# A change to a kernel

A Trainium2 kernel in Tile. Each change is traced through the code before it is run; then its result is given, and at the end why.

## The inputs

From the reference program:

~~~python
D_MODEL = 1024
BATCH = 1
SEQ = 1024
DEPTH = 1
DEC_BATCH = 8
DEC_SEQ = 1
PAST_LEN = 4096
PAGE_SIZE = 128
N_HEADS_A = 8
HEAD_DIM_A = 64
D_ATTN = N_HEADS_A * HEAD_DIM_A
DILATED_PATTERNS = ((128, 1), (512, 4), (2048, 16))
MAX_WINDOW = 2048
NUM_BUCKETS = 32
MAX_DISTANCE = 2048
N_HEADS_B = 16
HEAD_DIM_B = 64
D_INNER = N_HEADS_B * HEAD_DIM_B
N_SSM_GROUPS = 2
HEADS_PER_GROUP = N_HEADS_B // N_SSM_GROUPS
D_STATE = 128
CONV_WIDTH = 4
SSD_CHUNK = 128
D_XBC = D_INNER + 2 * N_SSM_GROUPS * D_STATE
D_MIX = D_ATTN + D_INNER
D_IN_PROJ = 3 * D_ATTN + D_INNER + D_XBC + N_HEADS_B
N_MEM = 256
N_HEADS_X = 4
HEAD_DIM_X = D_MODEL // N_HEADS_X
D_FF = ((8 * D_MODEL // 3 + 127) // 128) * 128
EPS = 1e-6
NEG_INF = -1e30
kernel_name = "hymba_dilated_ssd_macaron_step"
~~~

The reference program's inputs, by name, type and shape:

~~~text
x_prompt: float32 [1, 1024, 1024]
x_sample: float32 [8, 1, 1024]
cache_win_k: float32 [1, 8, 2048, 8, 64]
cache_win_v: float32 [1, 8, 2048, 8, 64]
cache_conv: float32 [1, 8, 3, 1536]
state_ssm: float32 [1, 8, 16, 64, 128]
cache_mem_k: float32 [1, 8, 256, 4, 256]
cache_mem_v: float32 [1, 8, 256, 4, 256]
mem_prompt: float32 [1, 256, 1024]
rel_bias: float32 [32, 8]
g_ffn1: float32 [1, 1024]
w1_gate: float32 [1, 1024, 2816]
w1_up: float32 [1, 1024, 2816]
w1_down: float32 [1, 2816, 1024]
g_mix: float32 [1, 1024]
w_in: float32 [1, 1024, 4112]
conv_w: float32 [1, 4, 1536]
conv_b: float32 [1, 1536]
dt_bias: float32 [1, 16]
a_log: float32 [1, 16]
d_skip: float32 [1, 16]
g_ssm: float32 [1, 1024]
w_out: float32 [1, 1536, 1024]
g_mem: float32 [1, 1024]
w_ck: float32 [1, 1024, 1024]
w_cv: float32 [1, 1024, 1024]
g_cross: float32 [1, 1024]
w_cq: float32 [1, 1024, 1024]
w_co: float32 [1, 1024, 1024]
g_ffn2: float32 [1, 1024]
w2_gate: float32 [1, 1024, 2816]
w2_up: float32 [1, 1024, 2816]
w2_down: float32 [1, 2816, 1024]
g_final: float32 [1024]
~~~

## The kernel

This version passes the check below. Parts that the changes do not touch are left out, as marked.

~~~python
import math
from contextlib import ExitStack, nullcontext
import numpy as np
import concourse.bass as bass
import concourse.tile as tile
from concourse import mybir
from concourse._compat import with_exitstack
F32 = mybir.dt.float32
F32R = mybir.dt.float32r
I32 = mybir.dt.int32
AF = mybir.ActivationFunctionType
OP = mybir.AluOpType
# ... lines 13 to 16 left out
T = SEQ + NDEC
DM = 1024
DFF = 2816
KD = DM // 128
EPS = 1e-6
NEG = -1e30
TGS = ((0, 344), (344, 344), (688, 344))
NTT = SEQ // 128
PA = 388
GR = ((0, PA), (PA, PA), (2 * PA, T - 2 * PA))
# ... lines 27 to 29 left out
FACTOR_ENG = "PPPPDDPPPPPPDP"
SQUARE_ENG = "DAAAAAADAAA"
WEIGHT_DVE = "0600075424654875"
ROWS = ("g_ffn1", "g_mix", "g_cross", "g_ffn2", "g_mem", "g_ssm", "conv_b", "conv_w", "g_final")
# ... lines 34 to 38 left out
def _shape_constants():
# ... lines 40 to 43 left out
    one = (np.arange(32)[:, None] == _bucket(d)[None]) & (c > 0)[None]
# ... lines 45 to 48 left out
    hot[:32] = np.concatenate([one, oned], 1)
    hot[32:, :RP] = lnc
    row = np.arange(128)
    heads = ((row % 8)[:, None] == (np.arange(512) // 64)[None]) & (row % 32 < 16)[:, None]
    tok = np.where(row % 32 < 16, row % 32 // 8 * 4 + row // 32, -1)
    tokens = np.stack([tok, row // 8], 1)[:, :, None] == np.arange(8)
# ... lines 55 to 58 left out
def tile_step(ctx, tc, a, o):
# ... lines 60 to 67 left out
    st = {}
    def phase(es, side="left", **pools):
        for key, bufs in pools.items():
            st["n"] = st.get("n", 0) + 1
            st[key] = es.enter_context(tc.tile_pool(name=f"{key}{st['n']}", bufs=bufs, side=side, reuse_waits="tile"))
# ... lines 73 to 75 left out
        tag, bufs = (("x1", 4), ("x1", 4), ("x2", 2), ("x3", 2))[k // 2]
# ... lines 77 to 83 left out
    sq_, acc_, g1_, u1_ = ring("tu", 4, PA), ring("ts", 3, PA), ring("tg", 2, PA), ring("tv", 2, 344)
    ip = sq_(128).bitcast(I32)
    nc.gpsimd.iota(ip, pattern=[[1, 128]], base=0, channel_multiplier=-1)
    ident = cp.tile([128, 128], F32, name="ident")
    nc.vector.tensor_scalar(ident, ip, 0.0, None, op0=OP.is_equal)
    triu = cp.tile([128, 128], F32, name="triu")
    nc.vector.tensor_scalar(triu, ip, 0.0, None, op0=OP.is_ge)
    one_d = cp.tile([128, 1], F32, name="one_d")
    nc.vector.memset(one_d, 1.0 / DM)
    one_g = cp.tile([128, 1], F32, name="one_g")
    nc.vector.memset(one_g, 1.0 / 512)
# ... lines 95 to 97 left out
    def PT(name="pt"):
        return pp.tile([128, 4, 128], F32, name=name, tag="t", bufs=2)
    def PO(name="po"):
        return pp.tile([128, 512], F32, name=name, tag="o", bufs=1)
    pair = ExitStack()
    def banks(shape, bufs):
        pair.close()
        st["n"] = st.get("n", 0) + 1
        st["pair"] = pair.enter_context(tc.tile_pool(name=f"pair{st['n']}", bufs=bufs, space=PSUM, reuse_waits="tile"))
        st["shape"], st["bufs"] = shape, bufs
# ... lines 108 to 110 left out
    banks((128, 512), 2)
    flat = lambda p: p.rearrange("p a b -> p (a b)")
    cols = {name: i * 8 for i, name in enumerate(ROWS[:6])}
    cols["g_final"] = 108
    vin = sq_(128)[:116]
    nc.scalar.dma_start(vin, a["rows"])
    gv = cp.tile([128, 116], F32, name="gv")
    pv = PT("pv")
    nc.tensor.transpose(pv[:, 0, :116], vin, ident[:116, :116])
# ... lines 120 to 123 left out
    def rstd(out, ms):
        pn, n = out.shape
        v, y, w = (cp.tile([128, 12], F32, name=nm, tag=nm, bufs=4)[:pn, :n] for nm in ("rs_v", "rs_y", "rs_w"))
        nc.vector.tensor_scalar(v, ms, EPS, None, op0=OP.add)
        nc.vector.tensor_scalar(w.bitcast(I32), v.bitcast(I32), 1, None, op0=OP.logical_shift_right)
        nc.vector.tensor_scalar(y.bitcast(I32), w.bitcast(I32), -1.0, float(0x5f3759df), op0=OP.mult, op1=OP.add)
        for i in range(3):
# ... lines 131 to 137 stand in the diff
        pf = flat(PT("prow"))
        for j in range(parts):
            q = min(j * w, n - w)
# ... lines 141 to 150 stand in the diff
    def norm(g, **kw):
        return {"g": g, "xh": [A(f"xh{k}") for k in range(KD)], "xl": [A(f"xl{k}") for k in range(KD)], **kw}
    def nstat(N, x, k, ti, eng=nc.gpsimd):
        t0, n = N["groups"][ti]
        s = slice(t0, t0 + n)
        acc = N["acc"][ti]
        q = N["sq"](n) if k else acc
        nc.scalar.activation(q, x[k][:, s], AF.Square)
# ... lines 159 to 165 stand in the diff
        nc.vector.scalar_tensor_tensor(l, x[k][:, s], g, h.bitcast(F32), op0=OP.mult, op1=OP.subtract)
    def wt(name, dt):
        return wp.tile([128, 1024], dt, name=name, tag="w", bufs=4)
    def wload(src, dve=0, dst=None):
        raw = wp.tile([128, 1040], F32, name="wr", tag="wr", bufs=2)
# ... lines 171 to 175 left out
        hi, lo = dst or (wt(nm, F32R) for nm in ("wh", "wl"))
        nc.scalar.copy(hi[:, :w], raw[:, :w])
# ... lines 178 to 192 left out
    P0, P1, R = (slice(t0, t0 + n) for t0, n in GR)
    NR = GR[2][1]
    MATS = ("B11", "B21", "B22", "T2", "T3", "T1", "T4")
    def pair_of(q, name, n):
        return tuple(q.tile([128, n], F32R, name=name + i) for i in "hl")
    def put(dst, src, eng):
        nc.scalar.copy(dst[0], src)
        eng.tensor_sub(dst[1], src, dst[0].bitcast(F32))
    def factors(es, side, F, names):
        phase(es, side, fr=1)
        for nm in names:
            n, w = (KD, NR) if nm == "R" else (KD // 2, PA)
            F[nm] = [pair_of(st["fr"], f"{nm}{k}", w) for k in range(n)]
# ... lines 206 to 232 stand in the diff
            normed(b, x, g, r, k, R)
            put(F["R"][k], b, nc.gpsimd if k % 2 else nc.vector)
    SUMS = {"S1": ("A21", "A22", OP.add), "S2": ("S1", "A11", OP.subtract), "S3": ("A11", "A21", OP.subtract),
            "S4": ("A12", "S2", OP.subtract)}
    def two(n):
        t = wt("fw", F32R)
        return t[:, :n], t[:, n:2 * n]
    def split(hl, src, like=lambda t: t):
        hi, lo = like(hl[0]), like(hl[1])
        st["turn"] = not st.get("turn")
        nc.scalar.copy(hi, src)
        (nc.vector if st["turn"] else nc.gpsimd).tensor_sub(lo, src, hi.bitcast(F32))
# ... lines 245 to 249 left out
    def three(ps, w, j, v, start, stop):
        js = slice(j * 128, (j + 1) * 128)
        for i, (l, m) in enumerate(((w[0], v[0]), (w[0], v[1]), (w[1], v[0]))):
            nc.tensor.matmul(ps, l[:, js], m, start=bool(start and not i), stop=bool(stop and i == 2), skip_group_check=True)
    ORDER = (("A11", 0, "B11", True), ("S2", 1, "T2", False), ("A12", 0, "B21", False), ("S3", 1, "T3", False),
# ... lines 255 to 261 stand in the diff
            if not m:
                return wt("fs", F32)
            if not held:
                held.append(rp.tile([128, T], F32, name="fs", tag="r"))
            return held[0]
        sets = [[PD("fb") for _ in range(3)] + [PO("fb")], [flat(PT("fb")) for _ in range(2)] + [PS("fb"), PS("fb")]]
        cut = lambda p: p[:, :2 * NR].rearrange("p (i t) -> p i t", t=NR)
        sets = [([p[:, :PA] for p in q[:3]], cut(q[3])) for q in sets]
        for bk, _ in sets:
            h = F["B11"][0][0]
            nc.tensor.matmul(bk[1], h[:, :128], h, start=True, stop=True, skip_group_check=True)
        def bank_set():
            st["set"] = not st.get("set")
            return sets[st["set"]]
# ... lines 276 to 280 left out
        def gate_up(m):
            q = m % 2
            g_, u_ = raw_(cols_of(wg, m * 128)), raw_(cols_of(wu, m * 128))
# ... lines 284 to 294 left out
            def rest(name, w):
                i = name in ("A21", "A22")
                first, last = name in ("A11", "A22"), name in ("A12", "A21")
                for j in range(4):
                    three(rb[:, int(i)], w, j, F["R"][j + (4 if name in ("A12", "A22") else 0)], first and j == 0, last and j == 3)
            def rest_end():
# ... lines 301 to 303 left out
                put(Hd["R"][q], hr, nc.vector)
            def evac(name):
                if name == "A11":
                    nc.scalar.copy(b2, b1)
                elif name == "S2":
                    e["U2"] = acc_(PA)
                    nc.scalar.copy(e["U2"], b2)
                elif name == "A12":
                    e["g0"] = g1_(PA)
                    nc.scalar.activation(e["g0"], b1, AF.Silu)
                elif name == "S3":
                    e["U3"] = acc_(PA)
                    nc.scalar.copy(e["U3"], b2)
                elif name == "S1":
                    e["u1"] = sq_(PA)
                    nc.vector.tensor_add(e["u1"], b3, e["U3"])
                elif name == "S4":
                    g1, u1 = g1_(PA), e["u1"]
# ... lines 322 to 324 left out
                    if Hd["plain"]:
                        put(Hd["B22" if q else "B12"], u1, nc.vector)
                    elif q:
                        b12, t1 = Hd["b"]
                        nc.vector.tensor_sub(t1, u1, t1)
                        put(Hd["T2"], t1, nc.vector)
                        put(Hd["B22"], u1, nc.gpsimd)
                        nc.vector.tensor_sub(b12, u1, b12)
                        put(Hd["T3"], b12, nc.gpsimd)
                elif name == "A22":
                    u0, u1 = sq_(PA), e["u1"]
                    nc.vector.scalar_tensor_tensor(u0, b2, 0.5, e["g0"], op0=OP.mult, op1=OP.mult)
                    put(Hd["B21" if q else "B11"], u0, nc.vector)
                    if Hd["plain"]:
                        pass
                    elif q:
                        t2 = Hd["b"][1]
                        nc.vector.tensor_sub(u0, u0, t2)
                        put(Hd["T4"], u0, nc.gpsimd)
                    else:
                        nc.vector.tensor_sub(u0, u1, u0)
                        put(Hd["T1"], u0, nc.gpsimd)
                        Hd["b"] = (u1, u0)
            late = m == 0
            early = {}
            for name, b, f, first in ORDER:
                if late and name == "A21":
# ... lines 352 to 354 left out
                w = early.pop(name, None) or mat(name)
                if f:
                    for j in range(4):
                        three(bk[b], w, j, F[f][j], first and j == 0, j == 3)
                if f:
                    evac(name)
# ... lines 361 to 366 stand in the diff
        def down(m0):
            ra, rb_ = (raw_(wd[m * 128:(m + 1) * 128]) for m in (m0, m0 + 1))
            sums = sums_of(1)
            twice = lambda t: t.rearrange("p (i c) -> p i c", i=2)
            for c in range(2):
# ... lines 372 to 379 left out
                def need(name):
# ... lines 381 to 384 left out
                    elif name in ("A12", "A22"):
                        pair(("A12", "A22"), wb)
                    else:
                        i = 0 if name in ("S1", "S2") else 2
                        for j, nm in enumerate((("S1", "S2"), ("S3", "S4"))[i // 2]):
                            add_up(nm, t, sums[:, (i + j) * 256:(i + j + 1) * 256])
                        pair(("S1", "S2") if i == 0 else ("S3", "S4"), sums[:, i * 256:(i + 2) * 256])
                U = []
                for u in range(2):
                    bk, r2 = bank_set()
                    U.append({"b": bk, "x": (x[2 * c + u], x[2 * c + u + 4]), "r": r2, "j": u})
                def evac(name, e):
                    b1, b2, b3 = e["b"]
                    xa, xb = e["x"]
                    add = nc.vector.tensor_add
                    if name == "A11":
                        nc.scalar.copy(b2, b1)
                    elif name == "S2":
                        add(xa[:, P1], xa[:, P1], b2)
                    elif name == "A12":
                        add(xa[:, P0], xa[:, P0], b1)
                    elif name == "S3":
                        add(xb[:, P1], xb[:, P1], b2)
                    elif name == "S1":
                        add(xb[:, P1], xb[:, P1], b3)
                    elif name == "S4":
                        add(xa[:, P1], xa[:, P1], b3)
                    elif name == "A22":
                        add(xb[:, P0], xb[:, P0], b2)
                def evac_r(name, e):
# ... lines 415 to 417 left out
                    elif name == "A22":
# ... lines 419 to 431 left out
        def down_last(m0):
            W = {}
            for i in range(2):
                t = raw_(wd[(m0 + i) * 128:(m0 + i + 1) * 128])
                for h, raw in enumerate((t[:, :512], t[:, 512:])):
                    W[i, h] = tuple(st["lw"].tile([128, 512], F32R, name=f"lw{j}", tag=f"lw{j}", bufs=4) for j in "hl")
                    put(W[i, h], raw, nc.gpsimd)
            for ti, (t0, n) in enumerate(GR):
                s = slice(t0, t0 + n)
                V = Hd["R"] if ti == 2 else (Hd[("B11", "B12")[ti]], Hd[("B21", "B22")[ti]])
                for b in range(KD):
# ... lines 443 to 445 left out
                    fin(b, ti)
        last = DFF // 128 - 2
        for m in range(0, DFF // 128, 2):
            for nm in MATS if m < last else ("B11", "B12", "B21", "B22"):
                Hd[nm] = tuple(hid(nm + i, F32R) for i in "hl")
            Hd["R"] = [tuple(st["fh"].tile([128, NR], F32R, name="hR" + i, tag="hR", bufs=4) for i in "hl") for _ in range(2)]
            Hd["plain"] = m == last
            for i in range(2):
                with nullcontext():
                    gate_up(m + i)
                if mid:
                    mid(m + i)
# ... lines 458 to 460 left out
            else:
                turn()
# ... lines 463 to 480 left out
    ph, pr_, sv, sx = ExitStack(), ExitStack(), ExitStack(), ExitStack()
    phase(sv, su=1)
    su = st["tp"] = st["su"]
    F = factors(pr_, "right", {}, MATS[:3] + ("R",))
    phase(sx, "right", sx=1)
    x = [X(k, f"x{k}") for k in range(KD)]
    r = rp.tile([128, T], F32, name="r", tag="r")
    msq, rc = (cp.tile([128, 11], F32, name=nm) for nm in ("msq", "rc"))
# ... lines 489 to 497 left out
    def w_next(i):
        if i < KD:
# ... lines 500 to 567 left out
    def x_in(t0, t1):
        s = slice(t0 * 128, min(t1 * 128, T))
        w = s.stop - s.start
        tiles = [(t, xin[t].shape[0], xin[t]) for t in range(t0, t1)]
        for k in range(KD):
            p = PO("px") if k % 3 == 1 else PS("px")
            for j, (t, n, xt) in enumerate(tiles):
                nc.tensor.transpose(p[:, j * 128:j * 128 + n], xt[:n, k * 128:(k + 1) * 128], ident[:n, :n])
            if k % 2:
                nc.scalar.copy(x[k][:, s], p[:, :w])
            else:
                nc.vector.tensor_copy(x[k][:, s], p[:, :w])
    def prep(k):
        ts = [sq_(PA) for _ in range(4)] if k % 2 else [acc_(PA), acc_(PA), acc_(PA), g1_(PA)]
        b11, b12, b21, b22 = ts
        for b, i, s in ((b11, k, P0), (b12, k, P1), (b21, k + 4, P0), (b22, k + 4, P1)):
            normed(b, x, "g_ffn1", r, i, s)
        eng = lambda i: nc.vector if FACTOR_ENG[i + 7 * (k % 2)] == "D" else nc.gpsimd
        put(F["B11"][k], b11, eng(0))
        put(F["B21"][k], b21, eng(1))
        nc.vector.tensor_sub(b11, b12, b11)
        put(F["B22"][k], b22, eng(2))
        nc.vector.tensor_sub(b12, b22, b12)
        nc.vector.tensor_sub(b22, b22, b11)
        put(F["T1"][k], b11, eng(3))
        put(F["T2"][k], b22, eng(4))
        nc.vector.tensor_sub(b21, b21, b22)
        put(F["T3"][k], b12, eng(5))
        put(F["T4"][k], b21, eng(6))
# ... lines 597 to 606 left out
    nc.vector.tensor_copy(relb[:, 8:].rearrange("k (b h) -> k b h", h=8), relb[:, None, :8].to_broadcast([40, 8, 8]))
    def bias_in(i):
# ... lines 609 to 612 left out
        def rest():
            p = flat(PT("prb"))
            nc.tensor.matmul(p[:nr, :n], wm, hot, start=True, stop=True)
            rb = stage()[:nr, :n]
            nc.scalar.copy(rb, p[:nr, :n])
# ... lines 618 to 621 left out
    for e in START:
# ... lines 623 to 625 left out
        elif e == "t":
            mem_t()
        elif e == "l":
# ... lines 629 to 631 left out
        elif e == "w":
            w_next(nw)
            nw += 1
        elif e == "h":
            bs.append(bias_in(nb))
            nb += 1
        elif e == "b":
            bs.pop(0)()
        elif e == "x":
            x_in(*groups.pop(0))
        elif e == "R":
            rows_in()
        elif e == "f":
            sx.close()
            factors(pr_, "right", F, MATS[3:])
        elif e == "k":
            mem_k(nk)
            nk += 1
        elif e == "v":
# ... lines 651 to 654 left out
        elif e in "0123":
            prep(int(e))
        elif e == "r":
            prep_r(F, x, "g_ffn1", r)
    taps_in()
    sv.close()
    phase(ph, fh=1)
    def mid1(m):
        if m == 3:
            with tc.issue_after(st["load"]):
                nc.sync.dma_start(o[10][0, :, 0:2], a["cache_conv"][0, :, 1:3])
        if m >= 4 and m % 2 == 0 and m < 20:
            h = m // 2 - 2
            with tc.issue_after(st["load"]):
                nc.sync.dma_start(u_scr[h], r_scr[h:h + 1].broadcast_to([128, RP]))
    mx0, lx = ExitStack(), ExitStack()
    M = {}
    def turn1():
        pr_.close()
        phase(mx0, "right", ap=1)
        phase(lx, lw=1)
        M.update(norm("g_mix", **stats(GR, sq_, g1_)))
    def fin1(b, ti):
        t0, n = GR[ti]
        nsplit(M, x, b, slice(t0, t0 + n))
        nstat(M, x, b, ti)
        if ti == 2:
            nc.sync.dma_start(x_scr[b * 128:(b + 1) * 128], x[b])
    ffn(x, F, a["w1_gate"][0], a["w1_up"][0], a["w1_down"][0], fin1, turn1, mid1)
    lx.close()
    ph.close()
    w_in = a["w_in"][0]
    mx = ExitStack()
    hx = ExitStack()
    phase(hx, hp=3)
    phase(mx, mp=1)
    mp = st["tp"] = st["mp"]
# ... lines 692 to 699 stand in the diff
            p = banks[ti] if banks else PD(name)
            dense(p[:, :n], [(blk(W, k), (N["xh"][k][:, s], N["xl"][k][:, s])) for k in range(KD)])
            evac(p[:, :n], s, n)
            if not ti:
                flush()
    r = M["r"]
    def qkv(hp):
        tag = "hb" if hp % 2 else "ha"
        q32, k32, v32 = (H(tag, nm)[:, :T] for nm in ("q32", "k32", "v32"))
# ... lines 709 to 713 left out
        pd8 = PT("pd8")
        for i, v in enumerate((q32, k32, v32)):
            nc.tensor.transpose(pd8[:8, i], v[:, SEQ:T], ident)
        for i, n in ((0, 2), (2, 1)):
            c8 = acc_()[:8, :n * 128]
            nc.vector.tensor_copy(c8, flat(pd8)[:8, i * 128:(i + n) * 128])
# ... lines 720 to 723 left out
    def conv_block(m):
# ... lines 725 to 729 left out
        def ev(p, s, n):
# ... lines 731 to 735 left out
            nc.scalar.copy(tail, raw[:, SEQ:SEQ + 11])
            cv = tq.tile([128, SEQ], F32, name="cv", tag="cv", bufs=1)
            nc.scalar.activation(cv, raw[:, 3:3 + SEQ], AF.Identity, scale=hw(3), bias=hv[:, gg, 0, mi:mi + 1])
            for i in range(3):
                nc.vector.scalar_tensor_tensor(cv, raw[:, i:i + SEQ], hw(i), cv, op0=OP.mult, op1=OP.add)
            th = raw[:, 3:3 + SEQ]
            nc.scalar.activation(th, cv, AF.Tanh)
            nc.vector.scalar_tensor_tensor(cv, th, 1.0, cv, op0=OP.add, op1=OP.mult)
            nc.sync.dma_start(xbc_scr[m * 128:(m + 1) * 128], cv)
            def rows():
                q = PD("pcv")
                nc.tensor.transpose(q[:11, :128], tail, ident)
                cvo = tq.tile([16, 128], F32, name="cvo", tag="cvo", bufs=1)[:11]
                nc.scalar.copy(cvo, q[:11, :128])
                nc.sync.dma_start(o[4][0, 0][:, m * 128:(m + 1) * 128], cvo[0:3])
                nc.sync.dma_start(o[10][0, :, 2, m * 128:(m + 1) * 128], cvo[3:11])
            late.append(rows)
        proj(M, W, ev, "pxbc")
    def z_block(m, tag=sq_):
        W = wload(cols_of(w_in, 1536 + m * 128))
        def ev(p, s, n):
# ... lines 757 to 759 left out
            nc.vector.scalar_tensor_tensor(th, th, 1.0, p, op0=OP.add, op1=OP.mult)
# ... lines 761 to 763 left out
    phase(pre, pq=1)
    pq = st["pq"]
    wdt = pq.tile([128, KD, 16], F32, name="wdt")
    nc.sync.dma_start(wdt, cols_of(w_in, 4096, 16))
    wdg = pq.tile([128, KD, 32], F32, name="wdg")
    nc.vector.memset(wdg, 0.0)
    for k in range(KD):
# ... lines 771 to 782 left out
    nc.vector.tensor_reduce(fold, ident.rearrange("p (i h) -> p h i", h=16), mybir.AxisListType.X, OP.add)
    for t0, n in TGS:
        s = slice(t0, t0 + n)
        p = PD("pdt")
        for k in range(KD):
# ... lines 788 to 790 left out
    pdt = flat(PT("pdtt"))
# ... lines 792 to 797 left out
    bc9 = lambda t: t[:, None, :].to_broadcast([128, 9, 16])
# ... lines 799 to 804 left out
    nc.vector.tensor_scalar(u_, e_, 2.0, None, op0=OP.add)
# ... lines 806 to 809 left out
    for m in range(17, 1, -2):
        nc.vector.scalar_tensor_tensor(w_, w_, 1.0 / m, u_, op0=OP.add, op1=OP.mult)
    nc.vector.scalar_tensor_tensor(w_, w_, 1.0, e_, op0=OP.add, op1=OP.mult)
    nc.vector.tensor_scalar(dtk, dtk, 0.0, None, op0=OP.max)
    nc.vector.scalar_tensor_tensor(dtk, w_, 2.0, dtk, op0=OP.mult, op1=OP.add)
# ... lines 815 to 818 left out
    pc = PT("pcs")
# ... lines 820 to 828 left out
    p = PT("pdd")
    nc.tensor.transpose(p[:32, 0, :8], dd, ident[:8, :8])
# ... lines 831 to 839 left out
    at = ExitStack()
    phase(at, tq=1)
    tq = st["tq"]
    SL = lambda name, bufs, dt=F32: tq.tile([128, 1024], dt, name=name, tag=name, bufs=bufs)
    def attention(hp, q32, k32, v32):
# ... lines 845 to 860 left out
        for e in range(2):
# ... lines 862 to 875 left out
            for b in range(NTT):
# ... lines 877 to 885 left out
                nm = tmp("nm", shape=(128, 1), bufs=4)
# ... lines 887 to 930 left out
    phase(sp_, sp=1)
# ... lines 932 to 986 left out
    p = PT("pgs")
    nc.tensor.transpose(p[:8, 0, :64], gs, ident[:64, :64])
# ... lines 989 to 1004 left out
    def pod_end():
# ... lines 1006 to 1009 left out
        p = PT("pod2")
# ... lines 1011 to 1026 left out
    b64 = lambda t, n=8: t[:, :, None].to_broadcast([128, n, 64])
    b128 = lambda t: t[:, None, :].to_broadcast([128, 8, 128])
    v8 = lambda t, n: t.rearrange("p (h n) -> p h n", n=n)
    def ssd(g, c):
# ... lines 1031 to 1048 left out
        p = PT("pcb")
        nc.tensor.matmul(p[:, 0], B[:, ck], C[:, ck], start=True, stop=True)
        nc.tensor.transpose(p[:, 1], B[:, ck], ident)
# ... lines 1052 to 1054 left out
        nc.scalar.copy(btk, p[:, 1])
# ... lines 1056 to 1058 left out
        p = PT("pxt")
        for j in range(4):
            nc.tensor.transpose(p[:, j], xc[4 * g + j][:, ck], ident)
        pst = PS("pst")
        xd = []
        for u in range(2):
            h4 = slice(g * 8 + u * 4, g * 8 + u * 4 + 4)
            xdt = g1_(256)
            nc.vector.tensor_mul(v8(xdt, 64), v8(flat(p)[:, u * 256:(u + 1) * 256], 64), b64(dtk[:, c, h4], 4))
# ... lines 1068 to 1070 left out
            xd.append(xdt)
        py = PO("py")
# ... lines 1073 to 1080 left out
        for j in range(4):
            m = 4 * g + j
            nc.vector.scalar_tensor_tensor(xc[m][:, ck], xc[m][:, ck], dsk[:, m:m + 1], py[:, j * 128:(j + 1) * 128],
                                           op0=OP.mult, op1=OP.add)
# ... lines 1085 to 1088 left out
        else:
            nc.scalar.copy(hn, pst)
        hst[g] = hn
    def state_out(g):
        p = PT("phs")
        for j in range(4):
            nc.tensor.transpose(p[:, j], hst[g][:, j * 128:(j + 1) * 128], ident)
        sg = sp.tile([128, 1024], F32, name="hsg", tag="E", bufs=2)[:, :512].rearrange("p (j n) -> p j n", n=128)
        nc.scalar.copy(sg, p)
        st["late"] = nc.sync.dma_start(o[5][0, 0, g * 8:g * 8 + 8].rearrange("(j e) p n -> (e p) j n", e=2), sg).ins
    def gate(g, ti):
# ... lines 1100 to 1102 left out
        for u in range(2):
            zt = (sp.tile([128, 1024], F32, name="zt", tag="E", bufs=2) if g and ti == 2 else H("ha", "zt"))[:, :2 * n].rearrange("p (j t) -> p j t", t=n)
            m = 4 * g + 2 * u
            nc.sync.dma_start(zt, z_scr[m * 128:(m + 2) * 128, s].rearrange("(j p) t -> p j t", p=128))
            for j in range(2):
                e = nc.vector if g and j else nc.gpsimd
                e.tensor_mul(xc[m + j][:, s], xc[m + j][:, s], zt[:, j])
                nc.scalar.activation(zt[:, j], xc[m + j][:, s], AF.Square)
            zs.append(zt)
# ... lines 1112 to 1118 stand in the diff
        for m in range(4 * g, 4 * g + 4):
            nc.scalar.activation(yh[m][:, s], xc[m][:, s], AF.Copy, scale=gain("g_ssm", m))
            nc.vector.scalar_tensor_tensor(yl[m][:, s], xc[m][:, s], gain("g_ssm", m), yh[m][:, s].bitcast(F32),
                                           op0=OP.mult, op1=OP.subtract)
    cct = mp.tile([128, 6, NDEC, 3], F32, name="cct")
# ... lines 1124 to 1126 left out
    def dec_conv(g):
# ... lines 1128 to 1131 left out
        pf = flat(PT("pcc"))
        for m in range(6):
            nc.tensor.transpose(pf[:, m * 24:(m + 1) * 24], cc_[:, m * 128:(m + 1) * 128], ident[:24, :24])
        nc.vector.tensor_copy(cct.rearrange("p m b i -> p (m b i)"), pf[:, :144])
        wb = lambda i: hv[:, g, i, :, None].to_broadcast([128, 6, NDEC])
# ... lines 1137 to 1143 left out
        nc.vector.scalar_tensor_tensor(xd, ct, 1.0, xd, op0=OP.add, op1=OP.mult)
        nc.vector.tensor_mul(dtx[g], xd[:, 0:4], ddb[:, 0, g * 4:g * 4 + 4])
        p = PT("pbc")
        for j in range(2):
            nc.tensor.transpose(p[:8, j], xd[:, 4 + j], ident)
        bcT = sq_()[:8, :256]
        nc.vector.tensor_copy(bcT, flat(p)[:8, :256])
        nc.sync.dma_start(bc_scr[g], bcT)
    def dec_ssm(g, b0):
        sv = H("hb", "sv")[:, :1024].rearrange("p (b j n) -> p b j n", b=2, n=128)
        hs = slice(g * 8, g * 8 + 8)
        for u in range(2):
            b = b0 + u
            nc.sync.dma_start(sv[:, u], a["state_ssm"][0, b, hs].rearrange("(j e) p n -> (e p) j n", e=2))
            bb = acc_()[:, :256]
# ... lines 1159 to 1164 left out
            nc.vector.tensor_mul(t1, sv[:, u], bb[:, None, 128:].to_broadcast([128, 4, 128]))
            nc.vector.tensor_reduce(yd[g][:, :, b], t1, mybir.AxisListType.X, OP.add)
            nc.sync.dma_start(o[11][0, b, hs].rearrange("(j e) p n -> (e p) j n", e=2), sv[:, u])
    def dec_out(g):
        nc.vector.tensor_mul(dtx[g], xcd[:, g, 0:4], dsk[:, g * 4:g * 4 + 4, None].to_broadcast([128, 4, NDEC]))
# ... lines 1170 to 1177 left out
    def wout_o(mp):
        for i, W in enumerate(w_out2(0, mp)):
            rows = slice((2 * mp + i) * 128, (2 * mp + i + 1) * 128)
            for t0, n in TGS:
                s = slice(t0, t0 + n)
                t_ = sq_()
# ... lines 1184 to 1188 left out
    def wout_a(mp):
        for i, W in enumerate(w_out2(1, mp)):
# ... lines 1191 to 1193 left out
            for t0, n in TGS:
# ... lines 1195 to 1197 left out
                t_ = sq_()
                nc.vector.tensor_mul(t_, p[:, :n], rg[0][:, s])
                nc.gpsimd.tensor_add(x[m][:, s], x[m][:, s], t_)
    yh, yl, rg = [None] * 8, [None] * 8, [None] * 2
# ... lines 1202 to 1220 left out
    rg[0] = sp.tile([128, T], F32, name="rg0", tag="bc4", bufs=4)
    big = lambda nm: sp.tile([128, T], F32R, name=nm, tag="bc4", bufs=4)
    rg[1] = big("rg1").bitcast(F32)
    gates = {0: (0, 0), 1: (0, 1), 2: (0, 2), 5: (1, 0), 7: (1, 1)}
    for c in range(NTT):
        ssd(1, c)
        flush()
# ... lines 1228 to 1233 left out
        if c == 1:
            oh, ol = [], []
            for k in range(4):
# ... lines 1237 to 1239 left out
                nc.scalar.copy(h_, ot)
                nc.vector.tensor_sub(l_, ot, h_.bitcast(F32))
                oh.append(h_)
                ol.append(l_)
        if c > 1 and c % 2:
            wout_o(c // 2 - 1)
        if c == 3:
            for m in range(4):
                yh[m], yl[m] = A(f"yh{m}"), A(f"yl{m}")
# ... lines 1249 to 1254 stand in the diff
    wout_o(3)
    for mp_ in range(2):
        wout_a(mp_)
    for m in range(4, 8):
        yh[m], yl[m] = (H(tag, nm, F32R)[:, :T] if m < 7 else big(nm) for nm, tag in (("yh", "ha"), ("yl", "hb")))
# ... lines 1260 to 1265 stand in the diff
        wout_a(mp_)
    N = norm("g_cross", **stats(TGS, acc_, sq_))
    for m in range(KD):
        W = wload(w_out[1024:].rearrange("(k p) n -> p k n", p=128)[:, :, m * 128:(m + 1) * 128])
        for ti, (t0, n) in enumerate(TGS):
# ... lines 1271 to 1273 left out
            t_ = sq_()
            nc.vector.tensor_mul(t_, p[:, :n], rg[1][:, s])
            nc.vector.tensor_add(x[m][:, s], x[m][:, s], t_)
            nstat(N, x, m, ti)
        nc.sync.dma_start(x2_scr[m * 128:(m + 1) * 128], x[m])
    for ti in range(3):
        for m in range(KD):
            nsplit(N, x, m, slice(TGS[ti][0], sum(TGS[ti])))
    sp_.close()
    mx.close()
    w_cq, w_co = a["w_cq"][0], a["w_co"][0]
    r = N["r"]
    cc = ExitStack()
    phase(cc, cq=1)
    cq = st["tp"] = st["cq"]
    banks((128, 512), 1)
    acts = [None] * KD
# ... lines 1291 to 1294 left out
    nc.vector.tensor_reduce(fold, ident.rearrange("p (g j) -> p j g", j=32)[:, :8], mybir.AxisListType.X, OP.add)
    def cross_q(h):
        q32[h] = [H(tag, "q32")[:, :T] for tag in ("ha", "hb")]
        cqd = cq.tile([8, 256], F32, name="cqd", tag="cqd", bufs=2)
        for d in range(2):
# ... lines 1300 to 1303 left out
            proj(N, W, ev, "pcq", [PS("pcq"), st["pair"].tile([128, 512], F32, name="pcq", tag="q", bufs=1), PO("pcq")] if h + 1 == d else None)
            def rows(d=d, q=q):
                p8 = PD("pq8")
                nc.tensor.transpose(p8[:8, :128], q[:, SEQ:T], ident)
# ... lines 1308 to 1310 left out
            late.append(rows)
        if h == 3:
            flush()
    def cross_dec(h):
# ... lines 1315 to 1319 left out
        for b0 in (0, 4):
            qb = cq.tile([128, 4, 256], F32, name="cqb", tag="cqb", bufs=1)
            nc.sync.dma_start(qb, bass.AP(tensor=cq_scr.tensor, offset=cq_scr[h, b0].offset, ap=[[0, 128], [1, 1024]]))
            for mt in range(2):
                kt = cached(a["cache_mem_k"], b0, mt)
                for b in range(4):
                    nc.vector.tensor_tensor_reduce(kt[:, b], kt[:, b], qb[:, b], 1.0, 0.0, OP.mult, OP.add,
                                                   sc[:, mt, b0 + b:b0 + b + 1])
        p = st["pair"].tile([128, 4, 128], F32, name="pcs2", tag="q", bufs=1)
        for mt in range(2):
            nc.tensor.transpose(p[:8, mt], sc[:, mt], ident)
        S8 = cq.tile([8, 256], F32, name="S8", tag="S8", bufs=1)
        nm8 = tmp("nm8", shape=(8, 2), bufs=2)
        pf = flat(p)[:8, :256]
        nc.vector.tensor_reduce(nm8[:, 0:1], pf, mybir.AxisListType.X, OP.max)
        nc.vector.tensor_scalar(nm8[:, 0:1], nm8[:, 0:1], -1.0, None, op0=OP.mult)
        nc.scalar.activation(S8, pf, AF.Exp, bias=nm8[:, 0:1], accum_out=nm8[:, 1:2])
# ... lines 1337 to 1339 left out
        for mt in range(2):
            nc.tensor.transpose(p[:, mt, :8], S8[:, mt * 128:(mt + 1) * 128], ident[:8, :8])
# ... lines 1342 to 1344 left out
        pof = flat(st["pair"].tile([128, 4, 128], F32, name="cpod", tag="q", bufs=1))
# ... lines 1346 to 1360 left out
        else:
            for d in range(2):
                h_, l_ = (t[:, SEQ:T] for t in acts[2 * h + d])
                nc.scalar.copy(h_, p[:, d, :8])
                nc.vector.tensor_sub(l_, p[:, d, :8], h_.bitcast(F32))
    def cross_att(h):
# ... lines 1367 to 1371 left out
        for src in (mkr, mvr):
            hh = cq.tile([128, 2, 256], F32R, name="mh", tag="mh", bufs=4)
            ll = cq.tile([128, 2, 256], F32R, name="ml", tag="mh", bufs=4)
            nc.scalar.copy(hh, src)
            nc.vector.tensor_sub(ll, src, hh.bitcast(F32))
            hl_.append((hh, ll))
        (mkh, mkl), (mvh, mvl) = hl_
        for hf in range(2):
            qh, ql = (cq.tile([128, 2, 512], F32R, name=nm, tag="qs", bufs=2) for nm in ("qh", "ql"))
            cs = slice(hf * 512, (hf + 1) * 512)
            for d in range(2):
                nc.scalar.copy(qh[:, d], q32[h][d][:, cs])
                nc.vector.tensor_sub(ql[:, d], q32[h][d][:, cs], qh[:, d].bitcast(F32))
            pr = X(4, "cpr")[:, :1024].rearrange("p (j m) -> p j m", m=256)
            for tt in range(2):
# ... lines 1387 to 1394 left out
                nm = tmp("cnm", shape=(128, 2), bufs=4)
                nc.vector.tensor_reduce(nm, ps, mybir.AxisListType.X, OP.max)
                nc.vector.tensor_scalar(nm, nm, -1.0, None, op0=OP.mult)
                sm = tmp("csm", shape=(128, 2), bufs=4)
                for u in range(2):
                    nc.scalar.activation(pr[:, tt * 2 + u], ps[:, u], AF.Exp, bias=nm[:, u:u + 1], accum_out=sm[:, u:u + 1])
# ... lines 1401 to 1405 left out
            for mt in range(2):
                p = PT("pct")
                for j in range(4):
                    nc.tensor.transpose(p[:, j], pr[:, j, mt * 128:(mt + 1) * 128], ident)
                nc.scalar.copy(th[:, mt], flat(p))
                nc.vector.tensor_sub(tl[:, mt], flat(p), th[:, mt].bitcast(F32))
            for d in range(2):
# ... lines 1413 to 1419 left out
                if h < 2:
                    og = cq.tile([128, 512], F32, name="cog", tag="cog", bufs=2)
                    nc.scalar.copy(og, po)
                    row = h * 256 + d * 128
                    nc.sync.dma_start(co_scr[row:row + 128, cs], og)
                else:
                    h_, l_ = (t[:, cs] for t in acts[2 * h + d])
                    nc.scalar.copy(h_, po)
                    nc.vector.tensor_sub(l_, po, h_.bitcast(F32))
    def cross_in(k):
# ... lines 1430 to 1432 left out
        nc.scalar.copy(h_, ot)
# ... lines 1434 to 1441 left out
    cross_q(3)
    for k in range(4):
        cross_in(k)
    acts[4:] = [(A("coh"), A("col")) for _ in range(4)]
    cross_dec(2)
# ... lines 1447 to 1462 stand in the diff
        for t0, n in TGS:
            s = slice(t0, t0 + n)
# ... lines 1465 to 1470 stand in the diff
        for m in range(KD):
            if not ti:
                t = A("cw")
                W[m] = wload(wco(1, m), dst=(t[:, :512], t[:, 512:1024]))
# ... lines 1475 to 1488 stand in the diff
        pl.close()
        pr_.close()
        phase(yx, "right", lw=1)
        st["tp"] = st["lw"]
        st["sqs"] = st["lw"].tile([128, T], F32, name="fsq")
    def fin2(b, ti):
        t0, n = GR[ti]
        s = slice(t0, t0 + n)
        acc = st["sqs"][:, s]
        q = st["lw"].tile([128, PA], F32, name="fq", tag="fq", bufs=3)[:, :n] if b else acc
        nc.scalar.activation(q, x[b][:, s], AF.Square)
        if b:
            (nc.vector if ti == 2 else nc.gpsimd).tensor_add(acc, acc, q)
        nc.scalar.activation(x[b][:, s], x[b][:, s], AF.Copy, scale=gain("g_final", b))
        if b == KD - 1:
# ... lines 1504 to 1510 left out
    def final_rstd(ti):
        pf = PO("pfs")
        for j, (t, tk) in enumerate(blocks(ti)):
            nc.tensor.matmul(pf[:tk.stop - tk.start, j:j + 1], st["sqs"][:, tk], one_d, start=True, stop=True)
        f = tmp("fr", shape=(128, 4), bufs=3)
        full = 3 if ti < 2 else 2
        rstd(f[:, :full], pf[:, :full])
        if full < 3:
            rstd(f[:NDEC, 2:3], pf[:NDEC, 2:3])
        return f
    def emit(ti):
        for j, (t, tk) in enumerate(blocks(ti)):
# ... lines 1523 to 1526 left out
            elif j % 2:
                ps = [flat(PT("pfn")) for _ in range(2)]
            else:
                ps = [PS("pf") for _ in range(2)]
            for k in range(KD):
                nc.tensor.transpose(ps[k // 4][:w, k % 4 * 128:k % 4 * 128 + 128], x[k][:, tk], ident)
# ... lines 1533 to 1539 stand in the diff
        'mem_prompt', 'rel_bias', 'g_ffn1', 'w1_gate', 'w1_up', 'w1_down', 'g_mix', 'w_in', 'conv_w', 'conv_b',
        'dt_bias', 'a_log', 'd_skip', 'g_ssm', 'w_out', 'g_mem', 'w_ck', 'w_cv', 'g_cross', 'w_cq', 'w_co', 'g_ffn2',
        'w2_gate', 'w2_up', 'w2_down', 'g_final']
_OUTS = [((1, 1024, 1024), 'float32'), ((8, 1, 1024), 'float32'), ((1, 1, 1024, 8, 64), 'float32'),
         ((1, 1, 1024, 8, 64), 'float32'), ((1, 1, 3, 1536), 'float32'), ((1, 1, 16, 64, 128), 'float32'),
         ((1, 1, 256, 4, 256), 'float32'), ((1, 1, 256, 4, 256), 'float32'), ((1, 8, 1, 8, 64), 'float32'),
         ((1, 8, 1, 8, 64), 'float32'), ((1, 8, 3, 1536), 'float32'), ((1, 8, 16, 64, 128), 'float32')]
def kernel(**inputs):
# ... lines 1548 to 1552 left out
    given["rows"] = np.concatenate([np.asarray(given.pop(name)).reshape(-1, 128) for name in ROWS])
# ... lines 1554 to 1559 left out
    for i, (shape, dtype) in enumerate(_OUTS):
        outs.append(nc.dram_tensor(f"out_{i}_dram", shape, mybir.dt.from_np(np.dtype(dtype)), kind="ExternalOutput").ap())
# ... lines 1562 to 1565 left out
~~~

## The check

Each version is built for the chip and then run in the instruction-level simulator with its race detector on. The run must end, and the outputs must be finite and agree with the reference within bounds. A version can fail by a data race, a semaphore race, a deadlock, NaN or inf, wrong values, a read of memory that it has not written, or a refusal by the build. The simulator fills memory that was never written with NaN and refuses most reads of bytes that still belong to an earlier tile. Tile gives a tile its slot at its first write; tiles of one tag take their slots in the order in which the code first writes them, while other ready work may be reordered; a deadlock over slots is found when the kernel is built.

## Change 1, to the kernel above

~~~diff
--- before.py
+++ after.py
@@ -131,7 +131,7 @@
             nc.vector.scalar_tensor_tensor(w, y, -0.5, y, op0=OP.mult, op1=OP.mult)
             nc.vector.tensor_mul(w, w, v)
             nc.vector.scalar_tensor_tensor(out if i == 2 else y, w, 1.5, y, op0=OP.add, op1=OP.mult)
-    def rstd_row(acc, one):
+    def rstd_start(acc, one):
         n = acc.shape[1]
         parts = -(-n // 128)
         w = -(-n // parts)
@@ -141,10 +141,15 @@
             nc.tensor.matmul(pf[:w, 500 + j:501 + j], acc[:, q:q + w], one, start=True, stop=True)
         c = cp.tile([128, 4], F32, name="rs_c", tag="rs_c", bufs=4)
         rstd(c[:w, :parts], pf[:w, 500:500 + parts])
-        for j in range(parts):
-            q = min(j * w, n - w)
-            nc.tensor.transpose(pf[:, q:q + w], c[:w, j:j + 1].to_broadcast([w, 128]), ident[:w, :w])
-        return pf[:, :n]
+        def finish():
+            pf = flat(PT("prow"))
+            for j in range(parts):
+                q = min(j * w, n - w)
+                nc.tensor.transpose(pf[:, q:q + w], c[:w, j:j + 1].to_broadcast([w, 128]), ident[:w, :w])
+            return pf[:, :n]
+        return finish
+    def rstd_row(acc, one):
+        return rstd_start(acc, one)()
     def stats(groups, acc, sq):
         return {"groups": groups, "acc": [acc(n) for _, n in groups], "sq": sq,
                 "r": rp.tile([128, T], F32, name="r", tag="r")}
@@ -159,7 +164,10 @@
         if k:
             N["add", ti] = (nc.vector if k == KD - 1 else eng).tensor_add(acc, acc, q).ins
         if k == KD - 1:
-            nc.scalar.copy(N["r"][:, s], rstd_row(acc, one_d))
+            row = rstd_start(acc, one_d)
+            N["row", ti] = lambda: nc.scalar.copy(N["r"][:, s], row())
+            if not N.get("later"):
+                N["row", ti]()
     def nsplit(N, x, k, s):
         g, h, l = gain(N["g"], k), N["xh"][k][:, s], N["xl"][k][:, s]
         nc.scalar.activation(h, x[k][:, s], AF.Copy, scale=g)
@@ -206,27 +214,6 @@
         return F
     def normed(out, x, g, r, k, s):
         nc.vector.scalar_tensor_tensor(out, x[k][:, s], gain(g, k), r[:, s], op0=OP.mult, op1=OP.mult)
-    def prep_p0(F, x, g, r):
-        F["b"] = []
-        for k in range(KD):
-            b = hid("pb")
-            normed(b, x, g, r, k, P0)
-            put(F["B11" if k < 4 else "B21"][k % 4], b, nc.gpsimd if k % 2 else nc.vector)
-            F["b"].append(b)
-    def prep_p1(F, x, g, r):
-        for k in range(KD // 2):
-            b11, b21, b12, b22 = F["b"][k], F["b"][k + 4], hid("pb"), hid("pb")
-            normed(b12, x, g, r, k, P1)
-            nc.gpsimd.tensor_sub(b11, b12, b11)
-            normed(b22, x, g, r, k + 4, P1)
-            put(F["B22"][k], b22, nc.gpsimd)
-            nc.vector.tensor_sub(b12, b22, b12)
-            nc.vector.tensor_sub(b22, b22, b11)
-            put(F["T1"][k], b11, nc.gpsimd)
-            put(F["T2"][k], b22, nc.vector)
-            nc.vector.tensor_sub(b21, b21, b22)
-            put(F["T3"][k], b12, nc.vector)
-            put(F["T4"][k], b21, nc.gpsimd)
     def prep_r(F, x, g, r):
         for k in range(KD):
             b = u1_(NR)
@@ -255,7 +242,7 @@
              ("S1", 2, "T1", True), ("S4", 2, "B22", False), ("A22", 1, "T4", False), ("A21", None, None, False))
     def hid(name, dt=F32):
         return st["fh"].tile([128, PA], dt, name=name, tag="hP", bufs=14)
-    def ffn(x, F, wg, wu, wd, fin, turn, mid=None):
+    def ffn(x, F, wg, wu, wd, fin, turn, mid=None, rest_in=None):
         Hd = {}
         held = []
         def sums_of(m):
@@ -361,6 +348,8 @@
                 if name[0] == "A" and not late:
                     rest(name, w)
             if late:
+                if rest_in:
+                    rest_in()
                 for name in ("A11", "A12", "A22", "A21"):
                     rest(name, mat(name))
             rest_end()
@@ -692,8 +681,9 @@
     pre = ExitStack()
     late = []
     def flush():
-        while late:
-            late.pop()()
+        todo, late[:] = late[:], []
+        while todo:
+            todo.pop()()
     def proj(N, W, evac, name="pj", banks=None):
         for ti, (t0, n) in enumerate(TGS):
             s = slice(t0, t0 + n)
@@ -1112,7 +1102,10 @@
         nc.gpsimd.tensor_add(zs[0], zs[0], zs[1])
         acc = zs[0][:, 0]
         nc.gpsimd.tensor_add(acc, acc, zs[0][:, 1])
-        late.append(lambda: nc.scalar.copy(rg[g][:, s], rstd_row(acc, one_g)))
+        def begin():
+            row = rstd_start(acc, one_g)
+            late.append(lambda: nc.scalar.copy(rg[g][:, s], row()))
+        late.append(begin)
     def gate_split(g, ti):
         t0, n = TGS[ti]
         s = slice(t0, t0 + n)
@@ -1249,6 +1242,7 @@
             for ti in range(3):
                 gate_split(0, ti)
     flush()
+    flush()
     dec_out(1)
     state_out(1)
     x = [None] * KD
@@ -1260,6 +1254,7 @@
     for ti in range(3):
         if ti == 2:
             gate(1, ti)
+            flush()
             flush()
         gate_split(1, ti)
     for mp_ in range(2, 4):
@@ -1447,16 +1442,9 @@
     cross_att(2)
     cross_dec(3)
     cross_att(3)
-    banks((128, 512), 2)
-    cc.close()
-    hx.close()
-    ph, pl, pr_ = ExitStack(), ExitStack(), ExitStack()
-    phase(ph, fh=1)
-    F = factors(pl, "left", {}, MATS[:3])
+    wco = lambda half, m: w_co[half * 512:half * 512 + 512].rearrange("(k p) n -> p k n", p=128)[:, :, m * 128:(m + 1) * 128]
     x = [None] * KD
-    N = stats(GR, acc_, sq_)
-    wco = lambda half, m: w_co[half * 512:half * 512 + 512].rearrange("(k p) n -> p k n", p=128)[:, :, m * 128:(m + 1) * 128]
-    for m in range(KD):
+    def wco_a(m):
         x[m] = X(m, f"x{m}")
         nc.sync.dma_start(x[m], x2_scr[m * 128:(m + 1) * 128])
         W = wload(wco(0, m))
@@ -1465,6 +1453,34 @@
             p = PD("pco")
             dense(p[:, :n], [(blk(W, k), (acts[k][0][:, s], acts[k][1][:, s])) for k in range(4)])
             nc.vector.tensor_add(x[m][:, s], x[m][:, s], p[:, :n])
+    for m in range(4):
+        wco_a(m)
+    banks((128, 512), 2)
+    cc.close()
+    hx.close()
+    ph, pl, pr_ = ExitStack(), ExitStack(), ExitStack()
+    phase(ph, fh=1)
+    F = factors(pl, "left", {}, MATS[:3])
+    N = stats(GR, acc_, sq_)
+    for m in range(4, KD):
+        wco_a(m)
+    N["later"] = True
+    F["v"] = {}
+    def prep_p0(k):
+        b = F["v"]["B21" if k >= 4 else "T1", k % 4] = hid("pb")
+        normed(b, x, "g_ffn2", N["r"], k, P0)
+        put(F["B11" if k < 4 else "B21"][k % 4], b, nc.gpsimd if k % 2 else nc.vector)
+    def prep_p1(k):
+        v = F["v"]
+        b11, b21, b12, b22 = v["T1", k], v["B21", k], *((hid("pb"), hid("pb")) if k < 3 else (g1_(PA), g1_(PA)))
+        normed(b12, x, "g_ffn2", N["r"], k, P1)
+        normed(b22, x, "g_ffn2", N["r"], k + 4, P1)
+        nc.vector.tensor_sub(b11, b12, b11)
+        put(F["B22"][k], b22, nc.gpsimd)
+        nc.vector.tensor_sub(b12, b22, b12)
+        nc.vector.tensor_sub(b22, b22, b11)
+        nc.gpsimd.tensor_sub(b21, b21, b22)
+        v["T2", k], v["T3", k], v["T4", k] = b22, b12, b21
     W = {}
     for ti, (t0, n) in enumerate(GR):
         s = slice(t0, t0 + n)
@@ -1475,14 +1491,26 @@
             p = PD("pco")
             dense(p[:, :n], [(blk(W[m], k), (acts[4 + k][0][:, s], acts[4 + k][1][:, s])) for k in range(4)])
             nc.vector.tensor_add(x[m][:, s], x[m][:, s], p[:, :n])
-            nstat(N, x, m, ti, nc.vector if ti else nc.gpsimd)
+            nstat(N, x, m, ti)
+            if ti and not m:
+                N["row", ti - 1]()
+            if ti == 1 and m:
+                prep_p0(m - 1)
+            if ti == 2 and m:
+                if m == 1:
+                    prep_p0(KD - 1)
+                elif m % 2:
+                    prep_p1(m // 2 - 1)
+    prep_p1(3)
     mx0.close()
     r = N["r"]
     factors(pr_, "right", F, ("R",) + MATS[3:])
-    with tc.issue_after(N["add", 1]):
-        prep_p0(F, x, "g_ffn2", r)
-    prep_p1(F, x, "g_ffn2", r)
-    prep_r(F, x, "g_ffn2", r)
+    for nm, eng in (("T2", nc.vector), ("T1", nc.gpsimd), ("T3", nc.vector), ("T4", nc.gpsimd)):
+        for k in range(KD // 2):
+            put(F[nm][k], F["v"][nm, k], eng)
+    def rest2():
+        N["row", 2]()
+        prep_r(F, x, "g_ffn2", r)
     yx = ExitStack()
     fr = {}
     def turn2():
@@ -1533,7 +1561,7 @@
             nc.vector.tensor_scalar(yt[:w, :512], ps[0][:w], fr[ti][:w, j:j + 1], None, op0=OP.mult)
             nc.scalar.activation(yt[:w, 512:], ps[1][:w], AF.Copy, scale=fr[ti][:w, j:j + 1])
             nc.sync.dma_start(o[0][0, tk] if t < NTT else o[1][:, 0], yt[:w])
-    ffn(x, F, a["w2_gate"][0], a["w2_up"][0], a["w2_down"][0], fin2, turn2)
+    ffn(x, F, a["w2_gate"][0], a["w2_up"][0], a["w2_down"][0], fin2, turn2, rest_in=rest2)
     yx.close()
     ph.close()
 _INS = ['x_prompt', 'x_sample', 'cache_win_k', 'cache_win_v', 'cache_conv', 'state_ssm', 'cache_mem_k', 'cache_mem_v',
~~~

### Trace

1. Hunks, in order.
- `rstd_row` is split into `rstd_start` and `finish`. `finish` takes a second `PT("prow")` (PSUM tag `t`, bufs 2), and `rs_c` (bufs 4) lives until it runs.
- `nstat`: the copy into `N["r"]` becomes `N["row", ti]`, deferred if `later`.
- The old `prep_p0` and `prep_p1` are removed.
- `ffn` gains `rest_in`, called when `late` (m == 0), before the `rest` matmuls.
- `flush` runs a snapshot of `late`.
- `gate` queues `begin`, which queues the row copy. Two extra `flush()` calls follow.
- The cross output: `wco_a(0..3)` moves before `banks`, `cc.close()` and `hx.close()`. New `prep_p0` and `prep_p1` use tag `hP` (bufs 14) and `tg` (bufs 2).
- The nstat engine, the interleaved preps, the T puts, `rest2`, and the second `ffn` call with `rest_in=rest2`.

2. `flush`. `todo, late[:] = late[:], []` evaluates its right side first, so `todo` holds the copy and `late` is emptied. Anything appended by `begin` waits for the next flush. Closures that append nothing run in the same LIFO order as before.

3. Is `rg[0]` complete before `wout_a` reads it? `gates` puts (0,0), (0,1), (0,2) at c = 0, 1, 2. If the unseen lines call `gate` after the flush of that trip, (0,2) begins at c = 3 and finishes at c = 4. `gate_split(0, ti)` at c == 3 reads only `xc` and the gain, not `rg`. (1,0) begins at 6 and finishes at 7. (1,1) is queued at 7, begins in the first flush after the loop and finishes in the second. (1,2) gets its own two flushes. `rg[1]` is first read in the later m loop. `acc`, `s` and `g` are locals of each `gate` call, so no late binding. Closed by `flush()` twice in both places.

4. `rstd_start` and an ordinary `rstd_row`. The first `prow` is written in columns 500 and up, read by `rstd`, and then free. The second `prow` is transposed into from `c` and read by the scalar copy. With one foreign PT tile live, the two `prow` tiles can follow each other in the other slot. With two foreign live PT tiles, neither could get a slot. The places where `row()` runs therefore matter.

5. `wco_a(0..3)` before the pools close. It uses `X(m)` for m = 0..3, tag `x1` with bufs 4, `PD`, `wload` and `acts[0..3]`. `cross_att` holds `X(4, "cpr")`, tag `x2`, which is a different tag. `acts[k]` for k < 4 are filled by `cross_in(k)` earlier. Here `PD` draws from a pool that `banks` does not close. No unwritten read is visible.

6. The preps, by hand. At ti = 1, m = 0: `N["row", 0]()`. m = 1..7: `prep_p0(0..6)`, which read r over P0, already written. At ti = 2, m = 0: `N["row", 1]()`. m = 1: `prep_p0(7)`. m = 3, 5, 7: `prep_p1(0)`, `(1)`, `(2)`; then `prep_p1(3)`. `hid` tiles: 8 + 3·2 = 14, equal to bufs 14. Trip k = 3 takes two from `g1_`, bufs 2. The r columns of P1 are written before `prep_p1(0)`.
Values: b11 = B12−B11, then b12 = B22−b12, b22 = B22−b11, b21 = B21−b22. These match the T1, T3, T2, T4 arithmetic of `prep`. B11 and B21 are put before their sources change, and B22 is put before b22 is overwritten; Tile orders that. The final puts read every `v` key, and each was set.

7. `N["row", 2]`. `rstd_start` runs at ti = 2, m = 7. Its `rs_c` tile stays live, and no four other `rs_c` tiles are visible before `rest2`. The ti = 2 accumulator is consumed by `rstd_start`, so the `ts` ring does not hold it. The remaining part, `finish`, is called in `rest2`, and so inside `ffn`, after the bank sets are made.

8. Which PT tiles live there? `ffn` begins with `sets = [[PD("fb") ... + [PO("fb")], [flat(PT("fb")) for _ in range(2)] + [PS("fb"), PS("fb")]]`. Both slots of tag `t` are meant for set 1, for the whole FFN. The warm matmul writes `bk[1]` of each set, so the second PT tile has a slot before m = 0. The first PT tile takes its slot only at its first write. Question: is that before `rest_in`?

9. Toggle count. `bank_set` does `st["set"] = not st.get("set")`, so its first call gives True, `sets[1]`. In the first `ffn`, `gate_up` runs for m = 0..21, 22 calls. `down` calls it 2·2 = 4 times each. The call in `gate_up` is in omitted lines, but any fixed count per trip is multiplied by 22, so even; `down_last`'s body runs 3·8 = 24 times, also even. The toggle is False again when the second `ffn` starts, so `gate_up(0)` draws `sets[1]` if it draws one set per m, as its use of one `b1, b2, b3` and one `rb` indicates. At m = 0 the ORDER loop first writes `bk[0]` with A11, `b1`, which is the first PT tile. All of ORDER precedes `if late: if rest_in: rest_in()`. Both `t` slots are then held by `fb` tiles.

10. Are they held past `rest_in`? `sets` is built once, and `sets[1]` is drawn again by `gate_up(2)` and by `down`, which writes `b1`, `b2`. A Tile release depends on all accessors, so neither `fb` tile is released until those later uses are done. `finish` executes `pf = flat(PT("prow"))` and a transpose into it, which needs a third slot of a two-slot tag.

11. Could the scheduler do the later `fb` uses first? The chain is: transpose → copy to `N["r"]` R columns → `prep_r` → `F["R"]` → `rest` matmuls → `rest_end` → `Hd["R"]`. `down(0)`'s remainder work needs `Hd["R"]`, and its weights come from rings of few slots (`w`, bufs 4). The `rest(name, mat(name))` calls of m = 0 also need `w` slots, in code order before those of later matrices. Later `fb` matmuls need weights whose slots come after these in the ring, while the slots held for `rest` cannot free until R exists. So the last `fb` access waits on `prow`, and `prow` waits on the last `fb` access: a cycle.

12. Does the first `ffn` contradict this? Its `fin1` reaches `rstd_row` through `nstat` only in `down_last`, at b = 7. The `gate_up` and `down` uses of `sets` are over by then; the matmul bank lines of `down_last` are omitted. `rest_in` is None there, and `mid1` issues only DMAs. The old `prep_r` ran before the second `ffn` with its row already in SBUF, so no PT was needed in mid-FFN.

13. Weighing. The gate pipeline, the prep values and the `hP` count close. The fault is the `PT("prow")` requested by `N["row", 2]()` in `rest2` while both slots of `t` belong to `fb` tiles with later accesses. It does not depend on timing and is met while slots are assigned, before any value is computed. The residual doubt is the omitted `bank_set` line in `gate_up`: had m = 0 used set 0, one slot would be open. The forecast is a deadlock found at build.

Verdict before the run: it deadlocks (chance of passing: 10 in 100).

### Result

The version deadlocked.

~~~text
DeadlockException: Deadlock detected!
Tile prow_20126 (needed by I-20127, InstMatmult from kernel.py::148) is waiting for a slot of tag 't' of pool 'psum' (bufs=2); all of that tag's slots are held by fb_19968, fb_19969.
Tile fw_20233 (needed by I-20234, InstTensorCopy from kernel.py::230) is waiting for a slot of tag 'w' of pool 'weights' (bufs=4); all of that tag's slots are held by fw_20162, fw_20177, fw_20192, fw_20207.
Tile fraw_20427 (needed by I-20428, InstDMACopy from kernel.py::235) is waiting for a slot of tag 'wr' of pool 'weights' (bufs=2); all of that tag's slots are held by fraw_20228, fraw_20230.
Tile fs_20232 (needed by I-20261, InstTensorTensor from kernel.py::266) is waiting for a slot of tag 'r' of pool 'rows' (bufs=1); all of that tag's slots are held by r_19092.
If the tiles on a line above must be live at the same time, raise bufs= for their tag or give some of them another tag.
  line 1590, in kernel: with tile.TileContext(nc, schedule_with_timeline_sim=True) as tc:
~~~

## Trying a fix

Steps 8 to 11 found it: `prow_20126`, the tile `finish` transposes into at line 148, waits behind `fb_19968` and `fb_19969`; the `w`, `wr` and `r` waits are the queue behind it. The repair must give that row, set off in `rest2`, a bank already held: `bk[0]`.

~~~diff
--- before.py
+++ after.py
@@ -142,6 +142,7 @@
         c = cp.tile([128, 4], F32, name="rs_c", tag="rs_c", bufs=4)
         rstd(c[:w, :parts], pf[:w, 500:500 + parts])
-        def finish():
-            pf = flat(PT("prow"))
+        def finish(pf=None):
+            if pf is None:
+                pf = flat(PT("prow"))
             for j in range(parts):
                 q = min(j * w, n - w)
@@ -166,5 +167,5 @@
         if k == KD - 1:
             row = rstd_start(acc, one_d)
-            N["row", ti] = lambda: nc.scalar.copy(N["r"][:, s], row())
+            N["row", ti] = lambda pf=None: nc.scalar.copy(N["r"][:, s], row(pf))
             if not N.get("later"):
                 N["row", ti]()
@@ -350,5 +351,5 @@
             if late:
                 if rest_in:
-                    rest_in()
+                    rest_in(bk[0])
                 for name in ("A11", "A12", "A22", "A21"):
                     rest(name, mat(name))
@@ -1509,6 +1510,6 @@
         for k in range(KD // 2):
             put(F[nm][k], F["v"][nm, k], eng)
-    def rest2():
-        N["row", 2]()
+    def rest2(pf):
+        N["row", 2](pf)
         prep_r(F, x, "g_ffn2", r)
     yx = ExitStack()
~~~

The row asks for no third slot. `bk[0]` has 388 columns and the row needs NR = 256. Its last printed reader in the trip is the A12 evacuation, and its next group starts with A11, whose start flag is true. Tile orders the copy before that reuse. The left-out lines might read the bank later, and a later fault may have been hidden by the build stop; a pass is likely. Chance of passing: 82 in 100.

The patched version passed the check.

The run confirms that the row in `bk[0]` breaks the wait and that the outputs agree; it was not run on a chip. The fault is cured and R stays deferred, but its transposes now wait for the A12 evacuation's read of that bank. "The repair must give that row" is too strong: `N["row", 2]()` called before `ffn` could find a slot, giving up that deferral. The left-out lines stay unread.

## Why change 1 failed

A tile waits while all slots of its tag are held, as the message states, and a wait closes on itself when the holders' later uses need that tile's result. Before the change, `nstat` finished the row of the second FFN's input ahead of that `ffn` call, so no row asked for a slot of tag `t` at m = 0; there only the first `fb` tile of that tag took its slot.

On a chip. The build stops while the instructions are being ordered, so no program exists and nothing reaches a chip.

The trace in hindsight. Steps 8 to 11 decided it. These three statements beside the argument are false. Step 3 says that `gate_split` reads only `xc` and the gain, but it also reads `yh`, which it has just written. Step 6 says that the final puts read every `v` key, but they read only the T1 to T4 keys; the `B21` keys are read in `prep_p1`. Step 12 says that `fin1` reaches `rstd_row` through `nstat`, but after the change `nstat` calls `rstd_start` and then `N["row", ti]()`. None of them affects the verdict. Recounted: 8 + 6 = 14 `hid` tiles, 22 `gate_up` calls, 4 `bank_set` calls per `down`, 3·8 = 24.

Step 11 left out two links the message shows, the waits for tags `r` and `wr`; its `w` link is confirmed. Step 3 rested on unseen `gate` calls, step 5 on the unprinted `PD`, step 9 on the left-out `bank_set` call in `gate_up`, step 12 on left-out `down_last` lines. The message settles the doubt left in step 13: both `fb` tiles had slots. The patched version keeps the flush and prep changes, so no fault that the check detects lies there.

To carry over. When a tile request is moved, for example into a callback, count the slots of its tag that are held where it then runs, and check whether the holders' later uses wait, through other full tags too, on what is computed from that tile.
